# A change to a kernel

A Trainium2 kernel in raw Bass. Each change is traced through the code before it is run; then its result is given, and at the end why.

## The inputs

From the reference program:

~~~python
D_MODEL = 2048
BATCH = 1
SEQ = 256
DEPTH = 1
GRID_W = 64
CTX_LEN = 256
D_MIX = D_MODEL
D_ATTN = D_MIX // 2
D_RWKV = D_MIX - D_ATTN
HEAD_DIM = 64
N_HEADS_A = D_ATTN // HEAD_DIM
N_KV_HEADS = 4
GQA_GROUP = N_HEADS_A // N_KV_HEADS
WINDOW = 128
BLOCK = 128
BAND = BLOCK + 2 * WINDOW
ROPE_BASE = 10000.0
RWKV_HEAD = 64
N_HEADS_R = D_RWKV // RWKV_HEAD
D_DECAY_LORA = max(32, int(round(1.8 * D_RWKV ** 0.5 / 32)) * 32)
D_AAA_LORA = max(32, int(round(1.8 * D_RWKV ** 0.5 / 32)) * 32)
D_GATE_LORA = max(32, int(round(0.6 * D_RWKV ** 0.8 / 32)) * 32)
D_FF = -(-(8 * D_MODEL) // (3 * 256)) * 256
NORM_EPS = 1e-6
LNX_EPS = 64e-5
MASK_VALUE = -1e30
ATTN_SPLITS = (D_ATTN, N_KV_HEADS * HEAD_DIM, N_KV_HEADS * HEAD_DIM)
RWKV_SPLITS = (D_RWKV, D_RWKV, D_RWKV, D_DECAY_LORA, D_DECAY_LORA, D_AAA_LORA, D_AAA_LORA, D_GATE_LORA)
D_IN_ATTN = sum(ATTN_SPLITS)
D_IN_RWKV = sum(RWKV_SPLITS)
D_IN = D_IN_ATTN + D_IN_RWKV
F32 = jnp.float32
DEPTH_2 = 2
def setup_inputs(seed=0):
    out = dict(first_inputs(seed))
    for name, value in second_inputs(seed + 1).items():
        if name != "x":
            out[name + "_2"] = value
    return out
def setup_inputs(seed=0):
    import zlib
    import numpy as np
    out = dict(_drawn_inputs(seed))
    spreads = {}
    factors = {'attn_sink': 8.0,
     'k_a': 4.019,
     'lnx_g': 7.203,
     'lnx_b': 8.0,
     'norm_b_2': 8.0,
     'mem_norm_g_2': 8.0,
     'kv_norm_g_2': 8.0,
     'final_norm_g_2': 2.727}
    for name, (base, spread) in spreads.items():
        noise = np.random.default_rng([zlib.crc32(name.encode()), seed]).standard_normal(out[name].shape)
        drawn = base * np.exp(spread * noise) if base else spread * noise
        out[name] = jnp.asarray(drawn.astype(out[name].dtype))
    for name, factor in factors.items():
        out[name] = (out[name] * factor).astype(out[name].dtype)
    return out
~~~

## The kernel

This version passes the check below. Parts that the changes do not touch are left out, as marked.

~~~python
import itertools
from collections import Counter
from contextlib import ExitStack
import numpy as np
import concourse.bass as bass
from concourse import mybir
F32 = mybir.dt.float32
F32R = mybir.dt.float32r
ALU = mybir.AluOpType
ACT = mybir.ActivationFunctionType
AX = mybir.AxisListType
MUL, ADD, SUB, MAX = ALU.mult, ALU.add, ALU.subtract, ALU.max
T = 256
# ... lines 14 to 18 left out
SEMAPHORES = (
    [f"raw{i}" for i in range(NRAW)]
# ... lines 21 to 28 left out
    + ["ev_s", "ev_v", "own_part", "rope_s", "rope_mm", "rope_g", "rope_v"]
# ... lines 30 to 42 left out
def weight_stream():
# ... lines 44 to 50 left out
    for kg, before in enumerate(BESIDE_NORM):
# ... lines 52 to 90 left out
    for j, (name, nt, kg) in enumerate(names):
        kind = {"ada": "raw", "w_gd": "tail"}.get(name, "split")
        out.append(Tile(j, name, nt, kg, 160 if name == "w_gd" else 256, kind, n, a))
        n, a = n + (kind != "raw"), a + (kind == "raw")
# ... lines 95 to 148 left out
class Program:
# ... lines 150 to 156 left out
        self.ps = self.A("ps")
        self.names()
    def sig(self, name, key, by=1):
        self.count[name] += by
        if self.live:
            assert self.table[name, key] == self.count[name], (name, key)
        else:
            assert (name, key) not in self.table, (name, key)
            self.table[name, key] = self.count[name]
        return self.sems[name]
    def wait_ge(self, name, key):
        if not self.live:
            return
        v = self.table[name, key]
        if v > self.seen.get(name, 0):
            self.seen[name] = v
            self.e.wait_ge(self.sems[name], v)
# ... lines 174 to 187 left out
    def bank(self, b, name, key):
        pass
    def X(self, b):
        return self.ps[:, 4 + b, :]
    def G(self, b):
        return self.ps[:, b, :]
# ... lines 194 to 198 left out
    def names(self):
# ... lines 200 to 202 left out
        self.tm = [A("tm")[:, i, :] for i in range(4)]
# ... lines 204 to 232 left out
        self.joint = {n: A(n).rearrange("p (x c n) -> p x c n", x=2, c=8) for n in
                      ("lw", "t", "u", "Pinv", "T1", "R", "U", "Z")}
# ... lines 235 to 267 left out
        both = [(fb, 0, "B", 128 * fb, "both", 0) for fb in range(2)]
# ... lines 269 to 295 left out
        self.rwkv_out(outs)
        self.f2 = self.fence()
        self.reload_x()
        for g in outs:
            rest(g)
        self.root_of_sums(3)
        for part, (k0, k1) in enumerate(((0, 4), (4, 8), (8, 11))):
            for j in range(2 * k0, 2 * k1):
                gate = self.gemm("ffn1", j, range(4), self.halved("B", "HA"), "v", lambda g, j=j: self.glu_gate(g, j))
                value = self.gemm("ffn3", j, range(4), self.halved("B", "HA"), "v", lambda g, j=j, k0=k0: self.swiglu(g, j, 2 * (j - 2 * k0)))
                if j:
                    rest(chain(gate, value))
                else:
                    self.beside(self.normed(3, 3, "HA"), gate, value)
            for n in range(8):
                rest(self.gemm("ffn2", n, range(k0, k1), self.halved("B", "HB"), "v2",
                               lambda j, n=n, part=part: self.ev_x(j, n, 5, 4 if part == 2 else None), kbase=k0))
        self.root_of_sums(4)
        self.norm_in_place(0, 4)
        self.rms(5, 0, 0)
        self.f4 = self.fence()
        self.begin_retention()
        self.m2, self.heads_begun, self.ring, self.ring_name = 0, 0, self.w2, "w"
        heads = self.pipeline(self.memory_groups(0, "w_in_a", 24) + self.retention_groups(), 3, self.normed(4, 5, "HA"))
        self.project("w_out_a", 0, 6, heads, 3)
        self.root_of_sums(6)
        self.f6 = self.fence()
        rest(self.pipeline(self.memory_groups(1, "w_in_b", 32), 2, self.normed(5, 6, "HA"), self.normed(6, 6, "HB")))
        self.f8 = self.fence()
        self.begin_dilated()
        heads = self.pipeline_tight(self.dilated_groups())
        self.project("w_out_b", 1, 7, heads, 2)
        self.root_of_sums(7)
        self.norm_in_place(1, 7)
        self.end()
    xonly = [(0, 256 * fb, "B", 128 * fb, "HA", 0) for fb in range(2)]
    def shift(self, k):
        return {1: self.mods[:, 0, 1, :], 2: self.mods[:, 0, 0, :], 3: self.mods[:, 3, 0, :]}[k]
    def ada_all(self):
        for nt in range(48):
            yield from self.ada(nt)
    def ev_lora(self, job):
        self.spills_done()
        self.ev_shift2(job, self.wdad, 0, 24)
    def squares(self, r):
        yield from range(6)
    def next_tile(self, name, nt, kg):
        i = self.i
        self.i += 1
        t = TILES[i]
        assert (t.name, t.nt, t.kg) == (name, nt, kg), (t.name, t.nt, t.kg, name, nt, kg)
        self.split_ahead(i)
        return t
    def split_ahead(self, i=None):
        for j in range(self.split, min((self.i if i is None else i) + AHEAD + 1, self.gate)):
            if TILES[j].kind != "raw":
                self.split_tile(TILES[j])
            self.split = j + 1
    def split_tile(self, t):
        pass
    def raw_of(self, t):
        return self.A("raw")[:, t.j % NRAW, 0:4 * t.w]
    def hi_lo(self, t):
        return self.A("wh")[:, t.n % NW, 0:4 * t.w], self.A("wl")[:, t.n % NW, 0:4 * t.w]
    def ada(self, nt):
        for kg in range(4):
            self.ada_tile(self.next_tile("ada", nt, kg))
            if nt not in (0, 16) and kg == 0:
                self.ada_part(nt - 1)
            if nt not in (0, 16) and kg == 2:
                self.ada_sum(nt - 1)
            if nt in (15, 47) and kg == 3:
                self.ada_part(nt)
                self.ada_sum(nt)
            yield
    def part(self, nt):
        return self.parts[nt % 2]
    def ada_bank(self, nt):
        return (4, 5, 7)[nt % 3]
    def norm_tm(self, k, c):
# ... lines 376 to 381 stand in the diff
        pass
    def ada_sum(self, nt):
        pass
    def gemm(self, name, nt, kgs, outs, frees, ev, w=256, kbase=0):
        nb = 1 + max(o[0] for o in outs)
        pool = 2 if self.ada_active else 4
        self.g = -(-self.g // nb) * nb
        job = Job((name, nt, kbase), [(self.g + b) % pool for b in range(nb)], outs[0][2][0] == "W")
        self.g += nb
        for b, at in enumerate(job.banks):
            self.bank(at, "ev_" + frees[0], (job.key, b if frees[1:] else 0))
        begun = set()
        kgs = list(kgs)
        for at, kg in enumerate(kgs):
            t = self.next_tile(name, nt, kg)
            self.products(t, job, outs, w, kg - kbase, begun, at == len(kgs) - 1)
            for o in outs:
                for a in ("HA", "HB") if o[4] in ("wide", "both") else (o[4],):
                    self.used[a] = t.n
            job.n = t.n
            yield
        ev(job)
    def products(self, t, job, outs, w, kg, begun, final):
        pass
    ada_active = False
    def halved(self, kind, acts):
        return [(i, 0, "WB", 128 * i, acts, 0) if kind == "B" else (i, 0, "WA", 0, acts, i) for i in range(2)]
    def low(self, job):
        return self.ps[:, job.banks[0]:job.banks[0] + 2, T:2 * T]
    def high(self, job):
        return self.ps[:, job.banks[0]:job.banks[0] + 2, 0:T]
    def memory_kv(self):
        for lay in range(2):
            for n in range(8):
                yield from self.gemm(f"mem{lay}", n, range(4), self.halved("B" if n < 4 else "A", "HB"), "v",
                                     lambda j, m=8 * lay + n: self.ev_mem(j, m))
    def dense(self):
        self.ada_active = True
        last = []
        def ev_q(job, n):
            self.ev_q(job, n)
            last.append((job, n))
        def rotated(g):
            for _ in g:
                if last:
                    self.rotate_q(*last.pop())
                yield
        for n in range(4):
            yield from rotated(self.gemm("w_q", n, range(4), self.xonly, "s", lambda j, n=n: ev_q(j, n)))
        for n in range(4):
            yield from rotated(self.gemm("w_r", n, range(4), self.xonly, "v", lambda j, n=n: self.ev_r(j, n)))
        outs = [(0, 256 * fb, "B", 32 * fb, "HA", 0) for fb in range(2)]
        yield from self.gemm("w_gd", 0, range(4), outs, "v", self.ev_gd, w=160)
        self.ada_active = False
    def nothing(self, *a):
        pass
    def no_steps(self, *a):
        return iter(())
    spills_done = begin = modulation = token_shift_gains = rms = root_of_sums = norm_in_place = nothing
    ev_shift2 = ev_kA = ev_vA = ev_q = rotate_q = ev_r = ev_gd = ev_mem = ev_x = glu_gate = swiglu = nothing
    reload_x = reload_x2 = begin_retention = begin_dilated = end = nothing
    normed = attn = no_steps
    def take(self):
        self.pairs_taken += 1
        return 2 * (self.pairs_taken % 2)
    pairs_taken = 0
    def chunks(self, n):
        return n, 3 - n if n < 4 else 11 - n
    def tokens(self, n, first=0):
        f, b = (64 * (ck - first) for ck in self.chunks(n))
        return slice(f, f + 64), slice(b + 63, b - 1 if b else None, -1)
    def prepare(self, n):
        self.pre_lw(n, self.take())
        yield
        self.pre_ab(n, self.take())
        yield
        self.pre_decay(n, self.take())
        yield
        self.pre_kd(n)
        yield
# ... lines 462 to 575 left out
    def tile(self, name, nt, kind, acts, finish):
        m = self.m2
        self.m2 += 1
        return m, self.then_rotate(self.gemm(name, nt, range(4), self.halved(kind, acts), "v2" if finish[:3] == "rot" else "v",
# ... lines 580 to 593 left out
    def finish(self, kind, job, m):
        if kind == "plain":
            self.tok[m] = [("ev_v", (job.key, 0))]
        elif kind == "gated":
            self.tok[m] = [("ev_v", (job.key, "g"))]
        else:
            self.tok[m] = [("rope_v", (self.ropes + c, "add")) for c in range(2)]
        self.finish_on(kind, job, m)
        if kind[:3] == "rot":
# ... lines 603 to 614 left out
        for tiles, after in groups:
# ... lines 616 to 625 left out
        before = None
        for tiles, after in groups:
# ... lines 628 to 668 left out
    def dilated_groups(self):
        self.m2 = 0
        self.gate_sum = self.A("tm")[:, 0:2, :]
# ... lines 672 to 715 left out
class Tensor(Program):
# ... lines 717 to 720 left out
    def bank(self, b, name, key):
        if b in self.leaves:
            self.wait_ge(*self.leaves[b])
        self.leaves[b] = (name, key)
    def rms(self, r, source, x):
        self.bank(4 + x, "mean_v", r)
        for q in range(4):
            self.wait_ge("sq_s", (r, q))
            for c in range(4):
                m = self.e.matmul(self.X(x)[:, 0:T], self.ones, self.work4[q][:, c, :], start=(q == 0 and c == 0), stop=(q == 3 and c == 3))
            m.then_inc(self.sig("sum_mm", (r, q)), 1)
    def squares(self, r):
        yield
        self.bank(6, "mean_v", r)
        for q in range(4):
            self.wait_ge("sq_s", (r, q))
            for c in range(4):
                m = self.e.matmul(self.X(2)[:, 0:T], self.ones, self.work4[q][:, c, :], start=(q == 0 and c == 0), stop=(q == 3 and c == 3))
            m.then_inc(self.sig("sum_mm", (r, q)), 1)
            yield
        yield
    def normed(self, k, r, dst):
        shift = k in SHIFTED
        for c in range(16):
            self.ready[dst, c] = ("n_lo_v" if shift or c % 2 == 0 else "n_lo_g", (k, c))
            yield
        yield
    def ada_tile(self, t):
        raw = self.raw_of(t).rearrange("p (c n) -> p c n", c=4)
        b = self.ada_bank(t.nt)
        if t.kg == 0:
            self.bank(b, "mod_v", t.nt)
        self.wait_ge("silu_v", "sc16")
        self.wait_ge(f"raw{t.j % NRAW}", t.j)
        for g in range(4):
            k = 4 * t.kg + g
            m = self.e.matmul(self.G(b)[32 * g:32 * g + 32, 0:256], self.sc16[:, 32 * k:32 * k + 32], raw[:, g, :],
                              start=(t.kg == 0), stop=(t.kg == 3), skip_group_check=True)
        m.then_inc(self.sig("ada_mm", t.a), 1)
    def ada_sum(self, nt):
        self.wait_ge("part_s", nt)
        part = self.part(nt)
        for fb in range(2):
            m = self.e.matmul(self.G(self.ada_bank(nt))[:, 256 + 2 * fb:258 + 2 * fb], part[:, 128 * fb:128 * fb + 128], self.cst("sel", 2),
                              start=True, stop=True, skip_group_check=True)
        m.then_inc(self.sig("ada_end", nt), 1)
    def products(self, t, job, outs, w, kg, begun, final):
        hi, lo = (v.rearrange("p (c n) -> p c n", c=4) for v in self.hi_lo(t))
        self.wait_ge("hi", t.n)
        self.wait_ge("lo_g" if t.n % 2 else "lo_v", t.n)
        for kc in range(4):
            for n, (bi, off, kind, c0, acts, tb) in enumerate(outs):
                k = kg * 4 + kc
                if acts == "wide":
                    acts, k = ("HA", k) if k < 16 else ("HB", k - 16)
                if acts == "both":
                    self.wait_ge(*self.ready["HA", k])
                    self.wait_ge(*self.ready["HB", k])
                    ah, al = (v[:, :, k, :] for v in self.context_and_x)
                else:
                    self.wait_ge(*self.ready[acts, k])
                    ah, al = (v[:, k, :] for v in self.acts[acts])
                if kind[0] == "W":
                    o = self.G(job.banks[bi]).rearrange("p (a n) -> p a n", a=2)
                    if kind == "WB":
                        wh, wl = hi[:, kc, c0:c0 + 128], lo[:, kc, c0:c0 + 128]
                        pairs = [(o[:, 0], wl, ah), (o, wh, self.hl[acts][:, :, k, :])]
                    else:
                        r = slice(128 * tb, 128 * tb + 128)
                        both = self.A("whl")[:, :, t.n % NW, 256 * kc:256 * kc + 256]
                        pairs = [(o[:, 0], al[:, r], hi[:, kc, :]), (o, ah[:, r], both)]
                elif kind == "B":
                    o = self.G(job.banks[bi])[:, off:off + (2 * T if acts == "both" else T)]
                    if acts == "both":
                        o = o.rearrange("p (a n) -> p a n", a=2)
                    wh, wl = hi[:, kc, c0:c0 + 128], lo[:, kc, c0:c0 + 128]
                    pairs = [(o, wh, ah), (o, wh, al), (o, wl, ah)]
                else:
                    o = self.G(job.banks[bi])[:, off:off + w]
                    r = slice(128 * tb, 128 * tb + 128)
                    pairs = [(o, ah[:, r], hi[:, kc, :]), (o, ah[:, r], lo[:, kc, :]), (o, al[:, r], hi[:, kc, :])]
                for m, (o, x, y) in enumerate(pairs):
                    p = self.e.matmul(o, x, y, start=bi not in begun, stop=final and kc == 3 and m == len(pairs) - 1, skip_group_check=True)
                    begun.add(bi)
# ... lines 805 to 813 stand in the diff
            self.ropes += 1
    def rotate_q(self, job, n):
        for fb in range(2):
            self.rope_product(self.ropes, ("ev_s", (job.key, fb - 1)), self.cst("rot32", 128))
            self.ropes += 1
    def attn(self):
        def scores(j):
            c, qb = divmod(j, 2)
            for half, r in enumerate(HALF):
                self.bank(4 + half, "at_v", (j, "mask"))
            self.wait_ge("rope_v", (2 + c, "add"))
            self.wait_ge("rope_v", (c // 4, "add"))
            self.wait_ge("ev_s", (("w_ka", 0, 0), ("c", c // 4)))
            for half, r in enumerate(HALF):
                m = self.e.matmul(self.X(half), self.qT[r, c, 128 * qb:128 * qb + 128], self.kA[r, c // 4, :], start=True, stop=True)
            m.then_inc(self.sig("at_mm", (j, "s")), 1)
        def transposes(j, half):
            p = self.pbuf[j % 2][:, half, :]
            self.bank(6, "at_s", (j, half, "pt"))
            self.wait_ge("at_v", (j, half, "p"))
            for k in range(4):
                m = self.e.transpose(self.X(2)[:, 128 * k:128 * k + 128], p[:, 128 * k:128 * k + 128], self.ident)
            m.then_inc(self.sig("at_mm", (j, half, "t")), 1)
        def products(j):
            c, qb = divmod(j, 2)
            if qb == 0:
                self.bank(7, "at_s", (c, "out"))
            self.wait_ge("at_s", (j, 1, "pt"))
            for b in range(2):
                self.wait_ge("ev_s", (("w_va", 0, 0), b))
            for k in range(4):
                for half, r in enumerate(HALF):
                    kv = 2 * (c // 4) + half
                    m = self.e.matmul(self.X(3)[r, 128 * qb:128 * qb + 128], self.vA[:, k, 64 * kv:64 * kv + 64],
                                      self.ptbuf[j % 2][:, half, k, :], start=(k == 0), stop=(k == 3))
            m.then_inc(self.sig("at_mm", (j, "o")), 1)
        scores(0)
        scores(1)
        yield
        for j in range(16):
            if j:
                products(j - 1)
            transposes(j, 0)
            yield
            transposes(j, 1)
            if j + 2 < 16:
                scores(j + 2)
            yield
        products(15)
        yield
    def key_norms(self):
        squares = self.A("sq2")
        self.bank(2, "kk_v", "max")
        o = self.G(2)[:, 0:64].rearrange("p (b c h) -> p b c h", b=4, c=8)
        yield
        for c in range(8):
            self.wait_ge("kk_s", ("sq", c))
            for b in range(4):
                m = self.e.matmul(o[:, b, c, :], squares[:, c % 2, 128 * b:128 * b + 128], self.blk[:, ::64], start=True, stop=True)
            m.then_inc(self.sig("kk_mm", c), 1)
            yield
        yield
    def key_scales(self):
        squares = self.A("sq")
        for c in range(8):
            self.bank(c % 2, "kk_v", ("kk", c))
            self.wait_ge("kk_s", ("wide", c))
            for b in range(4):
                m = self.e.matmul(self.G(c % 2)[:, 128 * b:128 * b + 128], squares[:, c, 128 * b:128 * b + 128], self.ident, start=True, stop=True)
            m.then_inc(self.sig("kk_mm", ("in", c)), 1)
            yield
    def bonus_a(self, c, k):
        aup = self.A("aup")
        self.bank(k, "out_s", (c, "th"))
        self.bank(k + 1, "out_s", (c, "th"))
        for d, h in enumerate(HALF):
            m = self.e.matmul(self.ps[:, k + d, 0:256], aup[h, 128 * c:128 * c + 128], self.wdad[h, 1, 256:512],
                              start=True, stop=True, skip_group_check=True)
        m.then_inc(self.sig("out_mm", (c, "a")), 1)
    def bonus_v(self, c, k):
        gup, gup2 = self.A("gup"), self.A("gup2")
        self.bank(k, "out_s", (c, "gate"))
        self.bank(k + 1, "out_v", (c, "bonus"))
# ... lines 897 to 903 left out
    def two_banks(self, k, name, key):
        self.bank(k, name, key)
        self.bank(k + 1, name, key)
# ... lines 907 to 978 left out
    def inv_t1(self, n, lv, s):
        q = self.sets[n % 2]
        self.bank(4 + s, "inv_v", (n, lv, s, "T1"))
# ... lines 982 to 991 left out
    def inv_x(self, n, lv, s):
        q, T1 = self.sets[n % 2], self.joint["T1"]
        self.bank(6 + s, "inv_v", (n, lv, s, "x"))
# ... lines 995 to 1004 left out
    def inv_xt(self, n, lv, s):
        q, T1 = self.sets[n % 2], self.joint["T1"]
        self.bank(4 + s, "inv_v", (n, lv, s, "xt"))
# ... lines 1008 to 1013 left out
    def adv_av(self, n, k):
        q = self.sets[n % 2]
        self.r_out = o = self.two_banks(k, "adv_s", (n, "R"))
# ... lines 1017 to 1022 left out
        m.then_inc(self.sig("adv_mm", (n, "AV" if n else "R")), 1)
    def adv_r(self, n, k):
        q, Z, o = self.sets[n % 2], self.joint["Z"], self.r_out
        if n:
# ... lines 1027 to 1032 left out
            m.then_inc(self.sig("adv_mm", (n, "R")), 1)
    def adv_u(self, n, k):
        q, R = self.sets[n % 2], self.joint["R"]
# ... lines 1036 to 1038 left out
        self.wait_ge("adv_s", (n, "R"))
        for c in range(8):
            for s in range(2):
                for h in HALF:
                    m = self.e.matmul(o[h, s, c, :], q["Xt"][h, s, c, :], R[h, s, c, :], start=True, stop=True)
# ... lines 1044 to 1074 left out
    def out_mean(self, p):
        y = self.yT[:, 2 * p:2 * p + 2, :].rearrange("p c n -> p (c n)")
        self.wait_fence(self.f1)
        self.bank(4 + p, "out_v", (p, "var"))
# ... lines 1079 to 1091 left out
    def add_squares(self):
        (r, n), self.sums = self.sums, None
        if n == 0:
            self.bank(4, "mean_v", r)
        self.wait_ge("sq_s", (r, n))
        sq = self.work4[4 + n % 3]
        for c in range(2):
            m = self.e.matmul(self.X(0)[:, 0:T], self.ones, sq[:, c, :], start=(n == 0 and c == 0), stop=(n == 7 and c == 1), skip_group_check=True)
# ... lines 1100 to 1110 left out
    def rotate(self, R, job, m):
        for c in range(2):
            self.rope_product(R + c, ("ev_v", (job.key, c)), self.cst("rot128", 128))
# ... lines 1114 to 1116 left out
    def mem_head(self, h, mk, mv, mq, mg, ch):
# ... lines 1118 to 1120 left out
        self.bank(4, "mh_s", (h, "p"))
# ... lines 1122 to 1129 left out
        self.bank(5, "mh_s", (h, "pt"))
# ... lines 1131 to 1137 left out
        self.bank(6, "mh_v", (h, "mix"))
# ... lines 1139 to 1146 left out
    def ret_head(self, h, mq, mk, mv, mg, c, last):
# ... lines 1148 to 1150 left out
        self.bank(4, "rh_v", (h, "s"))
# ... lines 1152 to 1157 left out
        self.bank(5, "rh_v", (h, "o"))
# ... lines 1159 to 1166 left out
        self.bank(6, "rh_v", (h, "ms"))
# ... lines 1168 to 1172 left out
    def dil_head(self, ms, c, h, last):
        at = lambda m: self.ring[m % len(self.ring)]
        qs, ks, vs = ([at(m) for m in ms[3 * i:3 * i + 3]] for i in range(3))
        ob = h % 2
        self.bank(4 + ob, "dh_v", (h, "mix"))
        for m in ms[0:6]:
            self.wait_tile(m)
        for qb in range(2):
# ... lines 1181 to 1184 left out
            for x in banks:
                self.bank(x, "dh_v", (u, "m"))
# ... lines 1187 to 1190 left out
            for x in banks:
                self.bank(x, "dh_s", (u, "pt"))
# ... lines 1193 to 1207 left out
class Scalar(Program):
# ... lines 1209 to 1211 left out
    def begin(self):
        self.wait_ge("ld_const", 0)
        self.act(self.tm[0][:, 0:32], self.cst("c", 32), ACT.Tanh, scale=0.5).then_inc(self.sig("silu_s", 0), 1)
# ... lines 1215 to 1252 left out
    def ada_part(self, nt):
# ... lines 1254 to 1256 left out
        self.act(self.part(nt), self.G(self.ada_bank(nt))[:, 0:256], ACT.Copy).then_inc(self.sig("part_s", nt), 1)
    def split_tile(self, t):
        hi, lo = self.hi_lo(t)
        self.wait_ge(f"raw{t.j % NRAW}", t.j)
# ... lines 1261 to 1273 left out
    def ev_shift2(self, job, dst, c, f):
        self.wait_ge("mm", job.n)
        self.wait_ge("gain_v", "ts")
        for fb in range(2):
            self.act(dst[:, c + fb, :], self.G(job.banks[fb]), ACT.Copy,
                     scale=self.ts_rem[:, f + fb:f + fb + 1]).then_inc(self.sig("own_part", (job.key, fb)), 1)
    def rope_raw(self, R, bank, off, w, scale, key):
        if R >= 4:
            self.wait_ge("rope_v", (R - 4, "add"))
        self.act(self.tm[R % 4], self.G(bank)[:, off:off + w], ACT.Copy, scale=scale).then_inc(self.sig("ev_s", key), 1)
    def ev_kA(self, job):
        self.wait_ge("mm", job.n)
        for fb in range(2):
            self.act(self.kA[:, fb, 256:512], self.G(job.banks[fb])[:, 0:256], ACT.Copy).then_inc(self.sig("ev_s", (job.key, ("c", fb))), 1)
            self.rope_raw(self.ropes, job.banks[fb], 256, 256, 1.0, (job.key, fb))
            self.ropes += 1
    def ev_vA(self, job):
        self.wait_ge("mm", job.n)
        for b in range(2):
            self.act(self.vA[:, 2 * b:2 * b + 2, :], self.G(job.banks[b]).rearrange("p (o n) -> p o n", o=2),
# ... lines 1294 to 1299 left out
    def ev_r(self, job, n):
        self.wait_ge("mm", job.n)
        self.wait_fence(self.hb_free)
        for fb in range(2):
            f = 2 * n + fb
            self.act(self.rT[:, f, :], self.G(job.banks[0])[:, 256 * fb:256 * fb + 256], ACT.Copy,
                     scale=self.ts_rem[:, f:f + 1]).then_inc(self.sig("own_part", (job.key, fb)), 1)
    def ev_gd(self, job):
        self.wait_ge("mm", job.n)
        self.wait_ge("ada_end", 47)
        for fb in range(2):
            self.act(self.gd[:, fb, :], self.G(job.banks[0])[:, 256 * fb:256 * fb + 256], ACT.Copy,
# ... lines 1312 to 1360 left out
    def rwkv_load(self):
# ... lines 1362 to 1364 left out
        self.wait_ge("rope_v", (9, "add"))
# ... lines 1366 to 1458 left out
    def adv_r(self, n, k):
        self.wait_ge("adv_mm", (n, "R"))
        if n:
            self.wait_ge("adv_mm", (n - 1, "U"))
        self.act(self.A("R"), self.pair(k), ACT.Copy).then_inc(self.sig("adv_s", (n, "R")), 1)
# ... lines 1464 to 1490 left out
    def split_mix(self, key, dst, c, n, src):
        if key[0] == "att":
            self.wait_fence(self.f1)
        elif key[0] == "rw":
            self.wait_ge("out_v", (key[1], "y3"))
        else:
# ... lines 1497 to 1501 left out
            elif b:
# ... lines 1503 to 1543 left out
        at = 8 * lay + n
# ... lines 1545 to 1547 left out
    def finish_on(self, kind, job, m):
        dst = self.ring[m % len(self.ring)]
        self.wait_ge("mm", job.n)
        if kind[:3] != "rot":
# ... lines 1552 to 1556 left out
        else:
            for c in range(2):
                R = self.ropes + c
                if R >= 4:
                    self.wait_ge("rope_v", (R - 4, "add"))
                self.act(self.tm[R % 4], self.G(job.banks[c])[:, T:2 * T], ACT.Copy, scale=ROT_SCALE[kind]).then_inc(
# ... lines 1563 to 1622 left out
class Vector(Program):
    own_sem, end_sem = "own_v", "end_v"
    def tt(self, out, a, b, op):
        return self.e.tensor_tensor(out, a, b, op)
# ... lines 1627 to 1633 left out
    def begin(self):
        self.wait_ge("silu_s", 0)
        self.stt(self.sc, self.tm[0][:, 0:32], 1.0, self.cst("c", 32), ADD, MUL).then_inc(self.sig("silu_v", "a"), 1)
# ... lines 1637 to 1647 left out
    def inverse_root(self, r, bank, group):
        t = self.rst[r % 2]
        self.wait_ge("sum_mm", group)
        if r >= 2:
            self.wait_own()
        self.ts1(t, bank[:, 0:T], 1.0 / 2048, 1e-6, MUL, ADD).then_inc(self.sig("mean_v", r), 1)
        self.wait_ge("root_s", r)
        self.e.reciprocal(t, t).then_inc(self.sig("rms_v", r), 1)
    def normed(self, k, r, dst):
        gain = {0: self.cst("mem_g", 16), 1: self.gs[:, 16:32], 2: self.gs[:, 0:16], 3: self.gs[:, 0:16], 4: self.cst("norm_a", 16),
                5: self.cst("norm_b", 16), 6: self.cst("kv_g", 16)}[k]
        src = {0: self.m32, 1: self.mix}.get(k, self.xt)
        if k == 3:
            self.wait_ge("mod_v", 39)
            self.stt(self.gs[:, 0:16], self.mods[:, 4, 0, :], 1.0, self.cst("norm2", 16), ADD, MUL).then_inc(self.sig("gain_v", "g2"), 1)
            self.wait_ge("gain_v", "g2")
        if k == 1 or k == 2:
            self.wait_ge("gain_v", "g1")
        self.wait_ge("rms_v", r)
        for c in range(16):
            tmp, later = self.norm_tm(k, c)
            if c >= later:
                self.wait_ge("n_hi", (k, c - later))
                self.wait_lo(k, c - later)
            elif k == 6:
                self.wait_ge("n_lo_v", (5, 14))
                self.wait_ge("n_lo_g", (5, 15))
            if k > 2:
                self.wait_x(c)
            self.stt(tmp, src[:, c, :], gain[:, c:c + 1], self.rst[r % 2], MUL, MUL).then_inc(self.sig("n_tmp", (k, c)), 1)
            if c:
                self.norm_lo(k, dst, c - 1)
            yield
        self.norm_lo(k, dst, 15)
        yield
    def norm_lo(self, k, dst, c):
        tmp, hi, lo = self.norm_tm(k, c)[0], self.acts[dst][0][:, c, :].bitcast(F32), self.acts[dst][1][:, c, :]
        if k in SHIFTED:
            self.wait_ge("n_hi", (k, c))
            self.stt(lo, tmp, self.shift(k)[:, c:c + 1], hi, ADD, SUB).then_inc(self.sig("n_lo_v", (k, c)), 1)
        elif c % 2 == 0:
            self.wait_ge("n_hi", (k, c))
            self.tt(lo, tmp, hi, SUB).then_inc(self.sig("n_lo_v", (k, c)), 1)
    def wait_lo(self, k, c):
        self.wait_ge("n_lo_v" if k in SHIFTED or c % 2 == 0 else "n_lo_g", (k, c))
    def wait_x(self, c):
        if c in self.xdone:
            self.wait_ge(*self.xdone[c])
    def ada_tile(self, t):
        pass
    def ada_sum(self, nt):
        dst = self.mod[:, 4 * nt:4 * nt + 4].rearrange("p (f t) -> p f t", t=2)
        src = self.G(self.ada_bank(nt))[:, 256:260].rearrange("p (f t) -> p f t", t=2)
        b = self.cst("ada_b", 96)[:, 2 * nt:2 * nt + 2].unsqueeze(2).to_broadcast([128, 2, 2])
        self.wait_ge("ada_end", nt)
        self.tt(dst, src, b, ADD).then_inc(self.sig("mod_v", nt), 1)
    def split_tile(self, t):
        if t.n % 2 == 0:
            hi, lo = self.hi_lo(t)
            self.wait_ge(f"raw{t.j % NRAW}", t.j)
            self.wait_ge("hi", t.n)
            self.tt(lo, self.raw_of(t), hi.bitcast(F32), SUB).then_inc(self.sig("lo_v", t.n), 1)
    def modulation(self):
        self.wait_ge("mod_v", 15)
        for t, at in ((0, 0), (1, 16)):
            self.stt(self.gs[:, at:at + 16], self.mods[:, 1, t, :], 1.0, self.cst("norm1", 16), ADD, MUL).then_inc(
                self.sig("gain_v", "g1" if t else "g1x"), 1)
    def ev_mem(self, job, m):
        v = self.spill[m % 6].rearrange("p (c n) -> p c n", c=2)
        self.wait_ge("ev_s", (job.key, "low"))
        self.tt(v, v, self.high(job), ADD).then_inc(self.sig("ev_v", (job.key, 0)), 1)
    def token_shift_gains(self):
        self.tt(self.ts_rem, self.ts[:, 0:28], self.ts[:, 28:56], ADD).then_inc(self.sig("gain_v", "ts1"), 1)
        self.wait_ge("gain_v", "ts1")
        self.ts1(self.ts_rem, self.ts_rem, -1.0, 1.0, MUL, ADD).then_inc(self.sig("gain_v", "ts"), 1)
    def shifted(self, dst, src, f, nseq, key, between):
        d3, s3 = (v.rearrange("p (q n) -> p q n", q=nseq) for v in (dst, src))
        self.stt(d3[:, :, 1:T], s3[:, :, 0:T - 1], self.ts[:, f:f + 1], d3[:, :, 1:T], MUL, ADD).then_inc(self.sig("ev_v", between), 1)
        self.wait_ge("ev_v", between)
        self.stt(d3[:, :, 0:T - 1], s3[:, :, 1:T], self.ts[:, 28 + f:29 + f], d3[:, :, 0:T - 1], MUL, ADD).then_inc(self.sig("ev_v", key), 1)
    def ev_shift2(self, job, dst, c, f):
        for fb in range(2):
            self.wait_ge("own_part", (job.key, fb))
            self.shifted(dst[:, c + fb, :], self.G(job.banks[fb]), f + fb, 2, (job.key, fb), (job.key, "p", fb))
    def rope_rest(self, R, dst, sin):
# ... lines 1733 to 1739 stand in the diff
        for fb in range(2):
            self.rope_rest(self.ropes, self.kA[:, fb, 0:256], self.sinr)
            self.ropes += 1
    def rotate_q(self, job, n):
        for fb in range(2):
            self.rope_rest(self.ropes, self.qT[:, 2 * n + fb, :], self.sinr)
            self.ropes += 1
    def ev_r(self, job, n):
        for fb in range(2):
            f = 2 * n + fb
            self.wait_ge("own_part", (job.key, 1))
            self.shifted(self.rT[:, f, :], self.G(job.banks[0])[:, 256 * fb:256 * fb + 256], f, 1, (job.key, fb - 1), (job.key, "p", fb))
    def ev_gd(self, job):
        for fb in range(2):
            self.wait_ge("own_part", (job.key, 1))
            self.shifted(self.gd[:, fb, :], self.G(job.banks[0])[:, 256 * fb:256 * fb + 256], 26 + fb, 1, (job.key, fb - 1), (job.key, "p", fb))
        for fb in range(2):
            self.wait_ge("own_part", (job.key, "t", fb))
            self.ts1(self.gd[:, fb, :], self.gd[:, fb, :], 0.5, 0.5, MUL, ADD).then_inc(self.sig("ev_v", (job.key, ("g", fb))), 1)
    def attn(self):
        negative = self.gs[:, 16:32]
        def scores(j):
            c, qb = divmod(j, 2)
            p, k = self.pbuf[j % 2], 8 * (j % 8)
            mx, nm, es = self.cols[:, k:k + 2], self.cols[:, k + 2:k + 4], self.cols[:, k + 6:k + 8]
            sink = self.sink[:, 2 * c:2 * c + 2]
            self.wait_ge("ld_attn", 0)
            self.wait_ge("at_s", (j, "c"))
            self.tt(p[:, :, 0:256], self.ps[:, 4:6, 0:256], bc(self.amask[:, qb, :], 2, 256), ADD).then_inc(self.sig("at_v", (j, "mask")), 1)
            self.wait_ge("at_v", (j, "mask"))
            self.e.tensor_reduce(mx, p, AX.X, MAX).then_inc(self.sig("at_v", (j, "mx")), 1)
            self.wait_ge("at_v", (j, "mx"))
            self.stt(nm, mx, -1.0, negative[:, 2 * c:2 * c + 2], MUL, ALU.min).then_inc(self.sig("at_v", (j, "nm")), 1)
            self.wait_ge("at_v", (j, "nm"))
            self.tt(es, nm, sink, ADD).then_inc(self.sig("at_v", (j, "sink")), 1)
        def soft(j):
            p, k = self.pbuf[j % 2], 8 * (j % 8)
            rs, es = self.cols[:, k + 4:k + 6], self.cols[:, k + 6:k + 8]
            self.wait_ge("at_s", (j, "es"))
            self.tt(rs, rs, es, ADD).then_inc(self.sig("at_v", (j, "rs")), 1)
            self.wait_ge("at_v", (j, "rs"))
            self.e.reciprocal(rs, rs).then_inc(self.sig("at_v", (j, "rc")), 1)
            self.wait_ge("at_v", (j, "rc"))
            for half in range(2):
                self.ts1(p[:, half, :], p[:, half, :], rs[:, half:half + 1], None, MUL).then_inc(self.sig("at_v", (j, half, "p")), 1)
        self.wait_ge("n_tmp", (1, 15))
        self.ts1(negative, self.sink, -1.0, None, MUL).then_inc(self.sig("at_v", "negative"), 1)
        self.wait_ge("at_v", "negative")
        scores(0)
        scores(1)
        soft(0)
        yield
        for j in range(16):
            if j + 1 < 16:
                soft(j + 1)
            yield
            if j + 2 < 16:
                scores(j + 2)
            yield
        yield
    def rwkv_begin(self):
        cols = self.cols
        self.wait_fence(self.f0)
        hk = self.A("hk")
        self.e.memset(self.PP[:, :, :, 0], 1.0).then_inc(self.own(), 1)
        self.e.memset(hk[:, 16:17], -0.5 * DECAY).then_inc(self.own(), 1)
        kac = self.cst("k_a", 8)
        self.ts1(cols[:, 16:24], kac, 0.5, None, MUL).then_inc(self.own(), 1)
        for d in range(2):
            self.ts1(hk[:, 8 * d:8 * d + 8], kac, 0.5, None, MUL).then_inc(self.own(), 1)
        self.ts1(cols[:, 24:32], kac, -1.0, 2.0, MUL, ADD).then_inc(self.own(), 1)
        self.ts1(cols[:, 32:48], self.cst("a0", 16), 0.5, None, MUL).then_inc(self.own(), 1)
    def key_norms(self):
        inverse = self.A("inv").rearrange("p b c h -> p (b c h)")
        for c in range(9):
            yield
        self.wait_ge("kk_mm", 7)
        self.ts1(inverse, self.G(2)[:, 0:64], 1e-12, None, MAX).then_inc(self.sig("kk_v", "max"), 1)
        self.wait_ge("kk_s", "rt")
        self.e.reciprocal(inverse, inverse).then_inc(self.sig("kk_v", "rc"), 1)
        yield
    def key_scales(self):
        for c in range(8):
            self.wait_ge("kk_mm", ("in", c))
            self.stt(self.A("kk")[:, c, :], self.kT[:, c, :], self.cst("k_k", 8)[:, c:c + 1], self.G(c % 2), MUL, MUL).then_inc(
# ... lines 1825 to 1985 left out
    def ev_x(self, job, n, gate, r):
# ... lines 1987 to 1990 left out
        if job.wide:
            parts = [(fb, self.G(job.banks[fb])[:, T * low:T * low + T], fb if low else ("high", fb)) for low in range(2) for fb in range(2)]
        else:
            parts = [(fb, self.G(job.banks[0])[:, T * fb:T * fb + T], fb - 1) for fb in range(2)]
# ... lines 1995 to 2028 left out
    def finish_on(self, kind, job, m):
# ... lines 2030 to 2033 left out
        elif kind == "gated":
# ... lines 2035 to 2045 left out
        else:
            for c in range(2):
                raw = self.tm[(self.ropes + c) % 4]
                self.wait_ge("ev_s", (job.key, ("low", c)))
                self.stt(raw, self.G(job.banks[c])[:, 0:T], ROT_SCALE[kind], raw, MUL, ADD).then_inc(self.sig("ev_v", (job.key, c)), 1)
    def rotate(self, R, job, m):
        for c in range(2):
            self.rope_rest(R + c, self.ring[m % len(self.ring)][:, c, :], self.sin2)
# ... lines 2054 to 2127 left out
class Gpsimd(Program):
    own_sem, end_sem = "own_g", "end_g"
    def tt(self, out, a, b, op):
        return self.e.tensor_tensor(out, a, b, op)
# ... lines 2132 to 2140 left out
    def split_tile(self, t):
        if t.n % 2:
            hi, lo = self.hi_lo(t)
            self.wait_ge(f"raw{t.j % NRAW}", t.j)
# ... lines 2145 to 2149 left out
    def rope_cos(self, R, raw, dst, cos):
        self.wait_ge(*raw)
        self.tt(dst, self.tm[R % 4], cos, MUL).then_inc(self.sig("rope_g", R), 1)
# ... lines 2153 to 2174 left out
    def rotate(self, R, job, m):
# ... lines 2176 to 2179 left out
        for c in range(2):
            self.rope_cos(R + c, ("ev_v", (job.key, c)), dst[:, c, :], self.cos2)
# ... lines 2182 to 2190 left out
class Sync(Program):
    def schedule(self):
# ... lines 2193 to 2198 left out
        for t in TILES:
# ... lines 2200 to 2207 left out
            if t.j >= NRAW:
                old = TILES[t.j - NRAW]
                if old.kind == "raw":
# ... lines 2211 to 2215 left out
            self.e.dma_start(self.raw_of(t), src.rearrange("p c n -> p (c n)")).then_inc(self.sig(f"raw{t.j % NRAW}", t.j, 16), 16)
# ... lines 2217 to 2231 left out
def memory(nc, base):
    m = {}
    def at(name, off, shape, dt=F32):
        m[name] = nc.alloc_sbuf_tensor_at(name, [128, *shape], dt, offset=base + off)[:]
    K = 1024
    at("raw", 0, [NRAW, 1024])
# ... lines 2238 to 2240 left out
    at("x", x, [16, T])
    at("xk", x, [8, 512])
    at("xw", x, [4096])
    at("halves", hbh, [4, 16, T], F32R)
    for i, n in enumerate(("hbh", "hbl", "hah", "hal")):
        m[n] = m["halves"][:, i, :, :]
    at("mix", mx, [24, T])
# ... lines 2248 to 2258 left out
    at("rst", c, [2, T])
    at("tm", c + 2048, [4, T])
# ... lines 2261 to 2267 left out
    at("hb_r", hbh, [8, T])
    at("hb_q", hbh + 8192, [8, T])
    for i, n in enumerate(("X1", "BT1", "Xt1", "btok1", "ktok1", "AKA1", "ar1", "vtok1", "T1", "R", "U", "Z", "Pinv", "lw")):
# ... lines 2271 to 2286 left out
    at("gate0", mx + 20 * K, [4, T])
    at("gate1", c - 6144, [4, T])
# ... lines 2289 to 2300 left out
        mem["ps"] = ctx.enter_context(nc.psum_tensor("ps", [128, 8, 512], F32))[:]
# ... lines 2302 to 2310 left out
def tables():
    f = np.float32
    p = np.arange(128)
    t = np.arange(T)
# ... lines 2315 to 2319 left out
    def rot(half):
# ... lines 2321 to 2327 left out
    c["rot32"], c["rot128"] = rot(16), rot(64)
# ... lines 2329 to 2334 left out
    c["attn_c"] = np.concatenate([np.cos(ang), np.sin(ang), amask.reshape(128, 512)], 1).astype(f)
    inv = (f(1.0) / (f(10000.0) ** np.linspace(0.0, 1.0, 64, dtype=f))).astype(f)
    ang = (t.astype(f)[None, :] * inv[p % 64][:, None]).astype(f)
    c["ret_c"] = np.concatenate([np.cos(ang), np.sin(ang)], 1).astype(f)
# ... lines 2339 to 2354 left out
def columns(v):
    return np.asarray(v).reshape(-1, 128).T
# ... lines 2357 to 2359 left out
def kernel(**inputs):
# ... lines 2361 to 2380 left out
    fmaj = lambda a: np.ascontiguousarray(a.T.reshape(16, 128, T).transpose(1, 0, 2))
# ... lines 2382 to 2399 left out
    io["x_keep"] = nc.dram_tensor("x_keep", (128, 16, T), F32, kind="Internal").ap()
    out = nc.dram_tensor("out_0", (128, 16, T), F32, kind="ExternalOutput").ap()
# ... lines 2402 to 2404 left out
    return np.ascontiguousarray(y.transpose(2, 1, 0).reshape(1, T, 2048))
~~~

## The check

Each version is built for the chip and then run in the instruction-level simulator with its race detector on. The run must end, and the outputs must be finite and agree with the reference within bounds. A version can fail by a data race, a semaphore race, a deadlock, NaN or inf, wrong values, a read of memory that it has not written, or a refusal by the build. The simulator fills memory that was never written with NaN and refuses most reads of bytes that still belong to an earlier tile.

## Change 1, to the kernel above

~~~diff
--- before.py
+++ after.py
@@ -376,6 +376,9 @@
         return (self.tm[2 * k - 2 + c % 2], 2) if k in (1, 2) else (self.tm[c % 4], 4)
     def rope_bank(self, R):
         return 6 if R < 2 else 2 + R % 2 if R < 10 else 7
+    def rope_out(self, R):
+        at = T * (R % 2) if R >= 10 else 0
+        return self.G(self.rope_bank(R))[:, at:at + T]
     def ada_tile(self, t):
         pass
     def ada_part(self, nt):
@@ -805,9 +808,12 @@
         p.then_inc(self.sig("mm", t.n), 1)
     def rope_product(self, R, raw, rot):
         b = self.rope_bank(R)
-        self.bank(b, "rope_v", (R, "sin"))
+        if R < 10:
+            self.bank(b, "rope_v", (R, "sin"))
+        elif R % 2 == 0:
+            self.bank(b, "rope_v", (R + 1, "sin"))
         self.wait_ge(*raw)
-        self.e.matmul(self.G(b)[:, 0:256], rot, self.tm[R % 4], start=True, stop=True).then_inc(self.sig("rope_mm", R), 1)
+        self.e.matmul(self.rope_out(R), rot, self.tm[R % 4], start=True, stop=True).then_inc(self.sig("rope_mm", R), 1)
     def ev_kA(self, job):
         for fb in range(2):
             self.rope_product(self.ropes, ("ev_s", (job.key, fb)), self.cst("rot32", 128))
@@ -1733,7 +1739,7 @@
         raw = self.tm[R % 4]
         self.wait_ge("rope_mm", R)
         self.wait_ge("rope_g", R)
-        self.tt(raw, self.G(self.rope_bank(R))[:, 0:256], sin, MUL).then_inc(self.sig("rope_v", (R, "sin")), 1)
+        self.tt(raw, self.rope_out(R), sin, MUL).then_inc(self.sig("rope_v", (R, "sin")), 1)
         self.wait_ge("rope_v", (R, "sin"))
         self.tt(dst, dst, raw, ADD).then_inc(self.sig("rope_v", (R, "add")), 1)
     def ev_kA(self, job):
~~~

### Trace

1. The diff by hunk.
- New helper `rope_out(R)`: for R >= 10 it picks columns `T * (R % 2)`, T = 256, of bank 7. Below 10 it picks columns 0:256 of `rope_bank(R)`.
- `rope_product` on Tensor: the `self.bank(...)` call stays for R < 10. For R >= 10 it runs only when R is even, under key `(R + 1, "sin")`. The matmul target becomes `rope_out(R)`.
- `rope_rest` on Vector: it reads `rope_out(R)` in place of columns 0:256.

2. Numbering of R. `ev_kA` uses R = 0, 1. `rotate_q` runs for n = 0..3 with two each, so R = 2..9. The first `rotate` job therefore has R = 10, 11, then 12, 13, and so on. Does an odd R ever open a pair? Both printed `rotate` methods loop `for c in range(2)` on `R + c`, so pairs start even.

3. Shape and space. R = 10 gives `G(7)[:, 0:256]` and R = 11 gives `G(7)[:, 256:512]`. The bank is 512 fp32, 2 KiB, so both halves fit, and each matmul output of 256 columns stays in one bank. The Vector operand is one PSUM tensor plus SBUF `sin`, which is legal. The writer and reader share the helper, so they name the same bytes.

4. Accumulation bits. The odd matmul has `start=True`, which clears the written bits of the whole bank, the even half included. Nothing accumulates in that half afterwards, and the data stays. Values are not harmed.

5. Can the new key deadlock? At R = 10 `bank(7, "rope_v", (11, "sin"))` waits for the previous leaver of bank 7 and records the new one. At R = 12 it waits for `(11, "sin")`. Vector signals that after `rope_mm` 11, which Tensor issued before reaching R = 12. The key is in the table, since Vector signs every R. No cycle arises there.

6. Reuse across pairs. Vector runs `(10, "sin")` then `(11, "sin")` in order, and `rope_rest` waits for the first before going on. Waiting on 11 covers both halves, so overwriting at R = 12 is ordered.

7. Inside a pair, what did the old call do at R = 11? It called `bank(7, ...)`, found `leaves[7] = ("rope_v", (10, "sin"))`, and waited for Vector's read of bank 7 to finish. The new code makes no bank call at odd R. Tensor at R = 11 has only `self.wait_ge(*raw)`, that is `("ev_v", (job.key, 1))`.

8. Does that remaining wait cover Vector's read for R = 10? `ev_v (job.key, 1)` comes from the `stt` in `finish_on`, which Vector issues before `rotate`. It precedes the read and says nothing about its end.

9. Is the read instead held until matmul 11 is done? Vector waits `rope_mm` 10 and `rope_g` 10. The `rope_mm` count steps by one per product, so the value for 10 is met when matmul 10 completes. `rope_g` 10 comes from Gpsimd `rope_cos`, which waits only for `ev_v (job.key, 0)`. Neither depends on matmul 11. The `then_rotate` body is left out, but the two products are adjacent in Tensor's loop with no other Vector signal between them.

10. Result for R = 10/11: Tensor may write bank 7, columns 256:512, on all 128 partitions while Vector reads bank 7, columns 0:256. The bytes are disjoint, but the Trainium skill's PSUM page states that two engines in one bank and quadrant collide even at disjoint columns, and that the guard must be by bank. A middle pair such as 14/15 and the last pair behave the same way.

11. Does the surrounding code treat disjoint halves as needing order? Vector's `ev_r` waits `own_part (job.key, 1)` before even the fb = 0 half, so Scalar's read of the other half of the bank is over. That matches the bank rule.

12. SBUF side: `tm[R % 4]` for 10 and 11 are slots 2 and 3. Vector overwrites `tm[2]` only after `rope_mm` 10 and `rope_g` 10. Scalar's reuse waits for `(R - 4, "add")`. These are unaffected.

13. Weighing. Values, space and progress hold. The fault is the dropped wait at odd R >= 10, leaving a Tensor write and a Vector read of bank 7 unordered. Actual overlap in time depends on when `rope_g` arrives, but no semaphore excludes it. A bank conflict is forecast at the first retention rotation.

Verdict before the run: it fails with a data race (chance of passing: 10 in 100).

### Result

The version failed with a data race.

~~~text
PsumBankConflict: PSUM bank conflict (core 0): DVE READ(ps) and the earlier PE WRITE(ps) both use PSUM bank 7, partitions 0-31, and nothing orders them: the earlier instruction is PE instruction #17156 and engine DVE is only synchronized with PE instructions through #17155.
Prior Instruction I-22772 :  PE Matmult wait:S[ev_v]>=256 out=[dt.float32@ps_set+3840:[[4096, 128], [1, 256]]] in=[dt.float32@tm_65_set+768:[[1024, 128], [1, 256]], dt.float32@const_56_set+512:[[1026, 128], [1, 128]]] start_tensor_calc=True stop_tensor_calc=True tile_size=(128, 128) tile_position=(0, 0)  update:S[rope_mm]++1
Current Instruction I-36837 : DVE TensorTensor wait:S[rope_g]>=11 out=[dt.float32@tm_65_set+512:[[1024, 128], [1, 256]]] in=[dt.float32@ps_set+3584:[[4096, 128], [1, 256]], dt.float32@phc_62_set+256:[[1536, 128], [1, 256]]] op=AluOpType.mult  update:S[rope_v]++1
~~~

## Trying a fix

Step 10 found it. PE #17156 writes ps+3840 from tm+768: bank 7, column 256, R = 11. The DVE line, rope_g>=11, reads ps+3584 into tm+512: R = 10, synchronized only through #17155. The first read must wait for the pair's second product, keeping Tensor free between them.

~~~diff
--- before.py
+++ after.py
@@ -1738,5 +1738,5 @@
     def rope_rest(self, R, dst, sin):
         raw = self.tm[R % 4]
-        self.wait_ge("rope_mm", R)
+        self.wait_ge("rope_mm", R + 1 if R >= 10 and R % 2 == 0 else R)
         self.wait_ge("rope_g", R)
         self.tt(raw, self.rope_out(R), sin, MUL).then_inc(self.sig("rope_v", (R, "sin")), 1)
~~~

At R = 10 Vector waits for rope_mm of 11, so both writes of bank 7 end before either read; Tensor's even-R bank call orders the next pair after both reads. The new wait needs only product 11, whose ev_v signal Vector gives in finish_on before rotate, so no cycle shows. The table holds the key because pairs start even. The left-out then_rotate body and a fault hidden behind this one remain the risks, both small. Chance of passing: 91 in 100.

The patched version passed the check.

The run confirms that waiting for the pair's second product satisfies the check for all the rotations it ran, with no deadlock; the patched version was not run on a chip. This cures the fault and keeps the packed halves and Tensor's single bank wait per pair. It gives up the overlap of Vector's first read with the second product. The printed code shows no other place to mend.

## Why change 1 failed

The rule comes from the Trainium skill's PSUM page: two engines must not use one bank and quadrant at once, even in disjoint columns.

Before the change, the unconditional `self.bank(b, "rope_v", (R, "sin"))` protected these lines: it held the odd product until the even read had ended.

A chip would be harmed whenever the two overlap: the page reports `PSUM_COLLISION`, status 1004, and mostly wrong data for the colliding read.

The trace in hindsight. The cause was reached, and steps 7 to 10 decided it. Step 2 miscounts: three `rotate` methods are printed, those of Tensor, Vector and Gpsimd, not two. Their loops show that a job takes R and R + 1, but the R passed to them comes from left-out lines, so that every pair starts even is not shown by the loops alone. The message shows it for the first pair.

Step 9 rested partly on left-out lines: `then_rotate` and the first lines of Gpsimd's `rotate` are not printed, so "Neither depends on matmul 11" could not be fully shown from the page. The message settles it for the first pair, which step 13 forecast. The failing run stopped there, so it did not test step 10's claim about later pairs such as 14/15. The patched version passed, and no second fault showed.

To carry over. When two results are packed into halves of one PSUM bank and the per-result bank wait is dropped, check that the first half's reader waits for the second half's matmul, or that this matmul waits for the reader; disjoint columns give no protection.
